# A change to a kernel

A Trainium2 kernel in raw Bass. Each change is traced through the code before it is run; then its result is given, and at the end why.

## The inputs

From the reference program:

~~~python
D_MODEL = 1024
BATCH = 1
SEQ = 512
DEPTH = 1
DEC_BATCH = 1
DEC_SEQ = 512
PAST_LEN = 128
GRID_W = 64
QBLK = 128
D_PLE = 256
EPS = 1e-6
H_A = 4
DH_A = 64
W_A = H_A * 2 * DH_A
H_B = 8
KV_B = 2
REP_B = H_B // KV_B
DH_B = 64
W_B = H_B * DH_B
ROPE_THETA = 10000.0
H_C = 8
DH_C = 64
W_C = H_C * DH_C
NA_ROWS = 8
NA_COLS = 16
T5_BUCKETS = 32
T5_MAX_DIST = 128
IN_SIZES = (
    2 * H_A * DH_A, 2 * H_A * DH_A, W_A, W_A,
    W_B, KV_B * DH_B, KV_B * DH_B, W_B,
    W_C, W_C, W_C, W_C,
    3 * D_MODEL,
)
IN_W = sum(IN_SIZES)
kernel_name = "hybrid_diff_gqa_natten_encoder"
_drawn_inputs = setup_inputs
def setup_inputs(seed: int = 0) -> dict:
    key = jax.random.key(seed)
    ks = jax.random.split(key, 20)
    f32 = jnp.float32
    def nrm(k, shape, scale):
        return jax.random.normal(k, shape, f32) * scale
    return {
        "x_prompt": nrm(ks[0], (BATCH, SEQ, D_MODEL), 1.0),
        "x_sample": nrm(ks[1], (DEC_BATCH, DEC_SEQ, D_MODEL), 1.0),
        "p_prompt": nrm(ks[2], (DEPTH, BATCH, SEQ, D_PLE), 1.0),
        "p_sample": nrm(ks[3], (DEPTH, DEC_BATCH, DEC_SEQ, D_PLE), 1.0),
        "t5_table": nrm(ks[4], (T5_BUCKETS, 2 * H_A), 0.2),
        "pre_norm_g": 1.0 + nrm(ks[5], (DEPTH, D_MODEL), 0.1),
        "w_in": nrm(ks[6], (DEPTH, D_MODEL, IN_W), D_MODEL ** -0.5),
        "lambda_qk": nrm(ks[7], (DEPTH, 4, DH_A), 0.1),
        "subln_g": 1.0 + nrm(ks[8], (DEPTH, 2 * DH_A), 0.1),
        "q_norm_g": 1.0 + nrm(ks[9], (DEPTH, DH_B), 0.1),
        "k_norm_g": 1.0 + nrm(ks[10], (DEPTH, DH_B), 0.1),
        "na_rpb": nrm(ks[11], (DEPTH, H_C, 2 * NA_ROWS - 1, 2 * NA_COLS - 1), 0.2),
        "w_branch_a": nrm(ks[12], (DEPTH, W_A, D_MODEL), W_A ** -0.5),
        "w_branch_b": nrm(ks[13], (DEPTH, W_B, D_MODEL), W_B ** -0.5),
        "w_branch_c": nrm(ks[14], (DEPTH, W_C, D_MODEL), W_C ** -0.5),
        "w_out": nrm(ks[15], (DEPTH, D_MODEL, D_MODEL), D_MODEL ** -0.5),
        "post_norm_g": 1.0 + nrm(ks[16], (DEPTH, D_MODEL), 0.1),
        "w_ple_proj": nrm(ks[17], (DEPTH, D_PLE, D_MODEL), D_PLE ** -0.5),
        "w_ple_gate": nrm(ks[18], (DEPTH, D_MODEL, D_MODEL), D_MODEL ** -0.5),
    }
def setup_inputs(seed=0):
    import zlib
    import numpy as np
    out = dict(_drawn_inputs(seed))
    spreads = {}
    factors = {'q_norm_g': 8.0, 'k_norm_g': 8.0, 'na_rpb': 3.795}
    for name, (base, spread) in spreads.items():
        noise = np.random.default_rng([zlib.crc32(name.encode()), seed]).standard_normal(out[name].shape)
        drawn = base * np.exp(spread * noise) if base else spread * noise
        out[name] = __import__('jax').numpy.asarray(drawn.astype(out[name].dtype))
    for name, factor in factors.items():
        out[name] = (out[name] * factor).astype(out[name].dtype)
    return out
~~~

## The kernel

This version passes the check below. Parts that the changes do not touch are left out, as marked.

~~~python
import concourse.bass as bass
from concourse import mybir
from contextlib import ExitStack
F32 = mybir.dt.float32
F32R = mybir.dt.float32r
ALU = mybir.AluOpType
ACT = mybir.ActivationFunctionType
AX = mybir.AxisListType
P = 128
D = 1024
KC = D // P
TOK = 1024
TILES = TOK // P
GROUPS = 2
SEQ = TOK // GROUPS
QT = SEQ // P
GRID_W = 64
ROWS = SEQ // GRID_W
CB = P // ROWS
HD = 64
UNITS = 4
D_PLE = 256
T5 = 32
REL = 2 * SEQ - 1
ZW = 16 * 6 + 64 * 7 + 16
WIN = (ROWS - 1) * GRID_W + 48
NBIAS = 7 * P
# ... lines 28 to 31 left out
LEAD = 8
# ... lines 33 to 35 left out
C_KEYS = [(0, 2), (0, 3), (1, 4), (2, 4)]
C_BIAS = [0, 2 * P, 2 * P, 5 * P]
N_A = 0
N_KQV = 16
N_MERGE = [19, 42, 74]
# ... lines 41 to 49 stand in the diff
    with ExitStack() as ctx:
        def sb(name, shape, dt=F32):
            return ctx.enter_context(nc.sbuf_tensor(name, shape, dt))
        def sem(name):
            return ctx.enter_context(nc.semaphore(name))
        h_hi = sb("h_hi", [P, KC, TOK], F32R)
        h_lo = sb("h_lo", [P, KC, TOK], F32R)
# ... lines 57 to 64 left out
        vg = sb("vg", [P, TOK])
# ... lines 66 to 68 left out
        tables = sb("tables", [P, 2 * NBIAS + ZW])
        w_hi = sb("w_hi", [P, 2, TOK], F32R)
        w_lo = sb("w_lo", [P, 2, TOK], F32R)
        stage = sb("stage", [P, 2, TOK])
# ... lines 73 to 76 left out
        ps = ctx.enter_context(nc.psum_tensor("ps", [P, 8, 512], F32))
        bias = tables[:, 0:2 * NBIAS].rearrange("p (e n) -> p e n", e=2)
# ... lines 79 to 84 stand in the diff
        ones2 = small[:, 4:6]
        lam_sum = small[:, 6:8]
        lam_exp = small[:, 8:10]
        x_ss = small[:, 16:24]
        x_rstd = small[:, 24:32]
# ... lines 90 to 92 left out
        const_in = sem("const_in")
        x_in = [sem(f"x_in{i}") for i in range(4)]
        lam_summed = sem("lambda_summed")
        lam_exped = sem("lambda_exp")
        ones_ready = sem("ones_ready")
        f_turned = sem("t5_bias_in_psum")
        f_saved = sem("t5_bias_in_sbuf")
        f_stored = sem("t5_bias_in_dram")
        raw_in = sem("raw_bias_in")
        raw_used = sem("raw_bias_spread")
        bias_ready = sem("bias_ready")
        w_in_slot = [sem("stage0_in"), sem("stage1_in")]
        w_hi_done = sem("w_hi_done")
        w_ready = sem("w_split")
        block_done = sem("block_done")
        x_sq = sem("x_squared")
        x_var = sem("x_variance")
        x_pow = sem("x_rstd_ready")
        x_scaled = sem("x_scaled")
        x_turned = sem("x_turned")
        h_hi_done = sem("h_hi_done")
        h_ready = sem("h_split")
        q_hi_done = sem("q_hi_done")
        q_ready = sem("q_split")
        k_hi_done = sem("k_hi_done")
        k_ready = sem("k_split")
        plain = sem("plain_saved")
        turned = sem("plain_turned")
        v_hi_done = sem("v_hi_done")
        v_ready = sem("v_split")
# ... lines 123 to 132 left out
        maxed = sem("max_ready")
# ... lines 134 to 144 left out
        y_ready = sem("y_written")
# ... lines 146 to 153 left out
        y_split = sem("y_split")
        mg_tanh = sem("merge_tanh_done")
        merged = sem("merged")
# ... lines 157 to 159 left out
        pool_entered = sem("gpsimd_entered")
        g_in = sem("post_gain_in")
# ... lines 162 to 167 stand in the diff
        r_pow = sem("out_rstd")
        x2_ready = sem("x2_ready")
        x2_copied = sem("x2_copied")
        x2_turned = sem("x2_turned")
# ... lines 172 to 181 left out
        banks = lambda b: ps[:, b:b + 2, :].rearrange("p b n -> p (b n)")
        flat = lambda t: t[:, :, :].rearrange("p a n -> p (a n)")
        x_row = lambda t: m[:, t, :, :].rearrange("p k q -> p (k q)")
        y_row = lambda i: y[:, bass.ds(i, 1), :].rearrange("p a n -> p (a n)")
        s_row = lambda slot: s[:, slot, :, :].rearrange("p e n -> p (e n)")
        m_tile = lambda t: m[:, bass.ds(t, 1), :, :].rearrange("p t k q -> p (t k q)")
        flat4 = lambda t: t[:, :, :, :].rearrange("p a b n -> p (a b n)")
        y_hi, y_lo = flat4(pt_hi), flat4(pt_lo)
        lhs = [(q_hi, q_lo), (k_hi, k_lo)]
        pg_parts = [(y_hi, y_lo), (h_hi[:, 0:4, :].rearrange("p a n -> p (a n)"), h_lo[:, 0:4, :].rearrange("p a n -> p (a n)"))]
        p_hi, p_lo = flat(v_hi), flat(v_lo)
# ... lines 193 to 198 stand in the diff
        RAW_ROW = [2 * NBIAS + ZW, P]
        def skewed(base, first, dims):
            return bass.AP(tensor=base.tensor, offset=base.offset + first, ap=dims)
# ... lines 202 to 205 left out
        def turned_probs(pt, j, near, both):
            g, qt = divmod(j, QT)
            lo, hi = C_KEYS[qt] if near else (0, QT)
# ... lines 209 to 220 left out
            def loop(self, i, per):
                self.start, self.per = self.base + self.n, per
                self.base, self.n = self.start + i * per, 0
            def leave(self, iterations):
                assert self.n == self.per, (self.n, self.per)
                self.base, self.n = self.start + iterations * self.per, 0
        block = ctx.enter_context(nc.Block())
        @block.sync
        def _(sp):
            def load_w(n, slot, src):
                sp.wait_ge(w_ready, LEAD + n - 1)
                sp.dma_start(stage[:, slot, 0:src.shape[-1]], src).then_inc(w_in_slot[slot], 16)
            def one(blocks, i):
                return blocks[bass.ds(i, 1)].rearrange("a p n -> (a p) n")
# ... lines 235 to 244 left out
            def load_rope(gain, swapped):
                sp.dma_start(rope_tab[:, 0:512], rope_cos).then_inc(rope_in, 16)
                sp.dma_start(rope_tab[:, 512:1024], rope_sin).then_inc(rope_in, 16)
                sp.dma_start(rope_tab[:, 1024:1152], gain.broadcast_to([P, P])).then_inc(rope_in, 16)
                sp.dma_start(rope_tab[:, 1152:1280], swapped.broadcast_to([P, P])).then_inc(rope_in, 16)
# ... lines 250 to 279 stand in the diff
                load_w(N_MERGE[0] + f, (N_MERGE[0] + f) % 2, w_gates[f])
            sp.wait_ge(roped, LEAD + 1)
# ... lines 282 to 289 left out
            with sp.Fori(0, UNITS) as i:
                for slot in range(4):
                    load_w(N_C + 4 * i + slot, slot % 2, one(w_qkvg_c, 4 * i + slot))
                    if slot % 2 == 1:
                        half = slot // 2
                        sp.wait_ge(rope_turned, LEAD + UNITS + 1)
                        sp.wait_ge(raw_used, LEAD + 8 + 2 * i + half)
                        row = rpb[bass.ds(2 * i + half, 1), :]
                        sp.dma_start(raw[:, 0:WIN], skewed(row, 0, [[GRID_W, ROWS], [1, CB], [1, WIN]])) \
# ... lines 299 to 308 stand in the diff
            sp.dma_start(p_raw, p_feat).then_inc(p_in, 16)
            for c in range(2):
                load_w(N_PG[0] + c, c, w_pg[c])
            with sp.Fori(1, TILES // 2) as i:
                for c in range(2):
                    load_w(N_PG[0] + 2 * i + c, c, one(w_pg, 2 * i + c))
                    sp.wait_ge(x2_ready, LEAD + 2 * i + c - 1)
                    sp.dma_start(y[:, c, :], one(x_tok, 2 * i + c)).then_inc(xr_in[c], 16)
# ... lines 317 to 336 left out
        def _(pool):
            steps = Steps(pool_step)
            def inv_sqrt(dst, src, signal):
                n = src.shape[-1]
                nc.gpsimd.tensor_tensor(dst, src, neg_half.broadcast_to([P, n]), ALU.pow).then_inc(signal, 1)
# ... lines 342 to 349 stand in the diff
                hi = w_hi[:, slot, 0:width] if hi is None else hi
                nc.gpsimd.tensor_tensor(dst, stage[:, slot, 0:width], f32(hi), ALU.subtract).then_inc(w_ready, 1)
            def split_merge(b, chunks):
# ... lines 353 to 357 left out
            with pool.Fori(0, UNITS) as i:
                split_w(N_A + 4 * i + 1, 1)
                pool.wait_ge(maxed, LEAD + 8 * i)
# ... lines 361 to 400 left out
            with pool.Fori(0, UNITS) as i:
                split_w(N_C + 4 * i + 1, 1)
                pool.wait_ge(maxed, LEAD + 8 * (2 * UNITS + i))
                for half in range(2):
                    pool.wait_ge(raw_in, 16 * 8 + 32 * i + 16 * half + 16)
                    first = 0
                    for kind, (t0, nt) in enumerate([(1, 2), (0, 3), (0, 2)]):
                        last = nc.gpsimd.tensor_tensor(
# ... lines 409 to 413 left out
                    last.then_inc(raw_used, 1)
                    pool.wait_ge(raw_used, LEAD + 8 + 2 * i + half + 1)
# ... lines 416 to 418 left out
            split_w(N_MERGE[2] + 1, 1)
# ... lines 420 to 435 stand in the diff
                    split_w(N_PG[1] + 2 * i + c, c, dst=pg_parts[1][1][:, cols], width=512,
                            hi=pg_parts[1][0][:, cols])
        @block.tensor
        def _(pe):
            mm = nc.tensor.matmul
            for signal in (f_turned, x_turned, block_done, turned, rope_turned, scores, p_turned, mixed,
                           ss_done, spread, r_done, x2_turned, pe_done):
                pe.sem_inc(signal, LEAD)
# ... lines 444 to 450 left out
            def project(n, slot, bank, chunks=range(KC)):
                if 0 in chunks:
                    pe.wait_ge(w_ready, LEAD + n + 1)
                for k in chunks:
                    done = project_part(slot, bank, k, k == 0, k == KC - 1)
                if KC - 1 in chunks:
                    done.then_inc(block_done, 1)
            def turn(src, bank, signal):
                for t in range(TILES):
                    done = nc.tensor.transpose(banks(bank)[:, t * P:(t + 1) * P], src[:, t * P:(t + 1) * P],
                                               ident[:, :])
                done.then_inc(signal, 1)
# ... lines 463 to 559 left out
            def merge_branch(b, f, n, slot):
# ... lines 561 to 570 left out
                done.then_inc(block_done, 1)
            def merge_rest(b):
# ... lines 573 to 576 left out
                with pe.Fori(1, KC // 2 - 1) as j:
                    for c in range(2):
                        f = 2 * j + c
                        merge_branch(b, f, n + 2 + 4 * j + 2 * c, slot)
# ... lines 581 to 600 stand in the diff
                n = N_A + 4 * i
                attend_qkv(i, i, n, False, False, GATE_SHARES_A, i, i, squares_taken)
                finish(i, False, False, lambda chunks: project(n + 4, 0, 4, chunks), lambda: project(n + 5, 1, 6))
# ... lines 604 to 609 left out
            pe.wait_ge(w_ready, LEAD + N_KQV + 2)
# ... lines 611 to 697 left out
            pe.wait_ge(merged, LEAD + 2 * KC)
# ... lines 699 to 707 left out
            finish(u, True, True, lambda chunks: project(N_MERGE[2], 0, 4, chunks), lambda: None)
            project(N_MERGE[2] + 1, 1, 6)
# ... lines 710 to 732 stand in the diff
                pe.wait_ge(x2_split, LEAD + t + 1)
                pe.wait_ge(o_ready, LEAD + t - 1)
                for k in range(KC):
                    for part, (a, w) in enumerate([(a_hi, g_hi), (a_hi, g_lo), (a_lo, g_hi)]):
# ... lines 737 to 750 stand in the diff
                with pe.Fori(0, TILES // 2 - 1) as i:
# ... lines 752 to 758 left out
                    turn_x2(last + 2, 0)
# ... lines 760 to 766 stand in the diff
            def split_w(n, slot, uses, dst=None, width=TOK):
                act.wait_ge(w_in_slot[slot], 16 * uses)
                if dst is None:
                    act.wait_ge(block_done, LEAD + n - 1)
                    dst = w_hi[:, slot, 0:width]
                nc.scalar.copy(dst, stage[:, slot, 0:width]).then_inc(w_hi_done, 1)
            def to_hi(dst, bank, scale, signal):
                nc.scalar.activation(dst, banks(bank), ACT.Copy, scale=scale).then_inc(signal, 1)
            def exp_probs(u, t, near, both):
                qt = t % QT
                lo, hi = C_KEYS[qt] if near else (0, QT)
                act.wait_ge(maxed, LEAD + 8 * u + t + 1)
# ... lines 779 to 881 left out
            def merge(b, split_out=None):
                n, slot = N_MERGE[b], N_MERGE[b] % 2
                uses = lambda k: (n + k) // 2 + 1
                def chunk(j, c):
                    k = 2 * c
                    split_w(n + 3 + k + 4 * j, 1 - slot, uses(3 + k) + 2 * j)
                    merge_tanh(b, 2 * j + c + 1, n + 1 + k + 4 * j, 1 - c)
                    split_w(n + 4 + k + 4 * j, slot, uses(4 + k) + 2 * j, width=512)
                for c in range(2):
                    chunk(0, c)
                with act.Fori(1, KC // 2 - 1) as j:
                    for c in range(2):
                        chunk(j, c)
                split_w(n + 15, 1 - slot, uses(15), width=512)
                merge_tanh(b, 7, n + 13, 1)
            act.wait_ge(f_turned, LEAD + 1)
# ... lines 898 to 912 stand in the diff
                n, uses = N_A + 4 * i, N_A // 2 + 2 + 2 * i
                attend_qkv(i, n, uses, False, False, 8, i + 1)
# ... lines 915 to 983 left out
            split_w(N_MERGE[2] + 2, 0, N_MERGE[2] // 2 + 2, width=512)
            merge_tanh(2, 0, N_MERGE[2], 0)
            for c in range(UNITS):
# ... lines 987 to 994 stand in the diff
                nc.scalar.activation(lhs[c][0][:, :], m_tile(2 * i + c), ACT.Copy, scale=0.5) \
                    .then_inc(mt_hi_done, 1)
            def out_tile(i, c, last):
                if c == 0:
                    m_hi(i, 1)
                elif not last:
# ... lines 1001 to 1022 stand in the diff
                nc.scalar.copy(p_hi[:, c * 256:(c + 1) * 256], p_raw[:, bass.ds((2 * i + c) * 256, 256)]) \
                    .then_inc(p_hi_done, 1)
            def embed(half, i, c, follow, copy):
# ... lines 1026 to 1030 left out
                if half == 0:
                    split_w(N_PG[1] + 2 * i + c, c, N_PG[1] // 2 + i + 1,
                            dst=pg_parts[1][0][:, bass.ds((2 * i + c) * 512, 512)], width=512)
                act.wait_ge(pe_done, LEAD + t + 1)
# ... lines 1035 to 1046 stand in the diff
                    embed(half, i, 1, (half, i + 1, 0), (half, i + 1, 1))
                embed(half, TILES // 2 - 1, 0, (half, TILES // 2 - 1, 1), (1, 0, 0) if half == 0 else None)
                embed(half, TILES // 2 - 1, 1, *([(1, 0, 0), (1, 0, 1)] if half == 0 else [None, None]))
        @block.vector
        def _(dve):
# ... lines 1052 to 1058 stand in the diff
                dve.sem_inc(signal, LEAD)
            def mean_square(ss, n, signal):
                nc.vector.tensor_scalar(ss, ss, 1.0 / n, EPS, ALU.mult, ALU.add).then_inc(signal, 1)
            def find_max(u, t, near, both):
                qt = t % QT
                lo, hi = C_KEYS[qt] if near else (0, QT)
                width = (hi - lo) * P
                dve.wait_ge(scores, LEAD + 8 * u + t + 1)
                st = stat[:, t % 2, :]
                if both and not near:
                    nc.vector.tensor_reduce(st[:, 2:4], ps[:, 4 + 2 * (t % 2):6 + 2 * (t % 2), :], AX.X, ALU.max,
                                            negate=True).then_inc(maxed, 1)
# ... lines 1071 to 1165 left out
            def split_y(b, c):
                dve.wait_ge(y_hi_done, LEAD + b * UNITS + c + 1)
                sub(y_lo[:, c * TOK:(c + 1) * TOK], y[:, c, :], y_hi[:, c * TOK:(c + 1) * TOK]).then_inc(y_split, 1)
            def merge_add(b, f, n, c):
                dve.wait_ge(mg_tanh, LEAD + b * KC + f + 1)
                dve.wait_ge(block_done, LEAD + n + 1)
                m_f = m[:, :, bass.ds(f, 1), :].rearrange("p t k q -> p t (k q)")
                by_tile = lambda ap: ap.rearrange("p (t q) -> p t q", t=TILES)
                if b == 0:
                    stt(out=m_f, in0=by_tile(s_row(c)), scalar=1.0, in1=by_tile(banks(2)), op0=ALU.add,
                        op1=ALU.mult).then_inc(merged, 1)
                else:
# ... lines 1178 to 1184 stand in the diff
                chunk(0, 0)
                if between:
                    between()
                chunk(0, 1)
                with dve.Fori(1, KC // 2 - 1) as j:
                    steps.loop(j - 1, 0 if b == 0 else 2)
# ... lines 1191 to 1201 stand in the diff
            steps.done(dve, nc.vector.tensor_scalar(subg, subg, 1.0 - LAMBDA_INIT, None, ALU.mult))
# ... lines 1203 to 1222 stand in the diff
                steps.loop(i, 8 + 8)
                dve.wait_ge(bias_ready, LEAD + i + 1)
# ... lines 1225 to 1341 left out
            finish(u, last, n, True, True, 5)
            for g in range(GROUPS):
# ... lines 1344 to 1350 stand in the diff
                    op0=ALU.mult, op1=ALU.subtract).then_inc(mt_ready, 1)
            def out_tile(i, c, last):
                if c == 0:
# ... lines 1354 to 1359 stand in the diff
                dve.wait_ge(g_in, 16)
                steps.done(dve, stt(out=s_row(c), in0=banks(2 * c), scalar=x_rstd[:, c:c + 1], in1=vg[:, :],
# ... lines 1362 to 1375 stand in the diff
                sub(lhs[c][1][:, :], banks(4 + 2 * c), lhs[c][0][:, :]).then_inc(x2_split, 1)
                dve.wait_ge(p_hi_done, LEAD + t + 1)
                sub(p_lo[:, c * 256:(c + 1) * 256], p_raw[:, bass.ds((2 * i + c) * 256, 256)],
                    p_hi[:, c * 256:(c + 1) * 256]).then_inc(p_split, 1)
            def embed(half, i, c, follow):
# ... lines 1381 to 1384 left out
                steps.done(dve, stt(out=e_tile(c), in0=e_tile(c), scalar=1.0, in1=ps[:, 2 + c, :], op0=ALU.add,
                                    op1=ALU.mult))
# ... lines 1387 to 1393 stand in the diff
                    embed(half, i, 0, (half, i, 1))
# ... lines 1395 to 1407 left out
def kernel(**inputs):
# ... lines 1409 to 1414 left out
    aq, ak, av, ag, bq, bk, bv, bg, cq, ck, cv, cg, mg = np.split(w_in, cuts, axis=1)
    def blocks(w, width):
        k = w.shape[0] // P
        return np.ascontiguousarray(
            w.reshape(k, P, -1, width).transpose(2, 1, 0, 3).reshape(-1, P, k * width))
    def zipped(*ws):
        return np.ascontiguousarray(np.stack([blocks(w, P) for w in ws], 1).reshape(-1, P, D))
# ... lines 1422 to 1427 left out
    queries_b, gates_b = blocks(bq[:, order], P), blocks(bg[:, order], P)
# ... lines 1429 to 1433 left out
    row = np.arange(SEQ) // GRID_W
# ... lines 1435 to 1447 left out
    for kind, start in enumerate([np.maximum(qcol - 8, 0), qcol - 8, np.minimum(qcol - 8, 0)]):
        inside = (rel_key[None] >= start[:, None]) & (rel_key[None] < start[:, None] + 16)
        mask[:, kind] = np.where(inside, 0.0, NEG)
# ... lines 1451 to 1458 stand in the diff
        w_branch=np.concatenate([blocks(f["w_branch_a"][0], P), blocks(f["w_branch_b"][0][order], P),
                                 blocks(f["w_branch_c"][0], P)]),
        w_out=np.ascontiguousarray(f["w_out"][0].reshape(KC, P, D)),
        w_pg=np.ascontiguousarray(f["w_ple_gate"][0].reshape(KC, P, 2, 512).transpose(2, 0, 1, 3)
                                  .reshape(2 * KC, P, 512)),
        w_pe=np.ascontiguousarray(f["w_ple_proj"][0].reshape(2, P, D)),
# ... lines 1465 to 1477 left out
    args = {name: nc.dram_tensor(f"in_{name}", a.shape, mybir.dt.from_np(a.dtype), kind="ExternalInput").ap()
            for name, a in data.items()}
    args["f_scratch"] = nc.dram_tensor("f_scratch", (8, TOK), F32, kind="Internal").ap()
    args["out"] = nc.dram_tensor("out", (TILES, P, D), F32, kind="ExternalOutput").ap()
# ... lines 1482 to 1485 left out
~~~

## The check

Each version is built for the chip and then run in the instruction-level simulator with its race detector on. The run must end, and the outputs must be finite and agree with the reference within bounds. A version can fail by a data race, a semaphore race, a deadlock, NaN or inf, wrong values, a read of memory that it has not written, or a refusal by the build. The simulator fills memory that was never written with NaN and refuses most reads of bytes that still belong to an earlier tile.

## Change 1, to the kernel above

~~~diff
--- before.py
+++ after.py
@@ -41,9 +41,10 @@
 N_B = 35
 N_C = 58
 N_OUT = 90
-N_PG = [N_OUT + KC, N_OUT + 2 * KC + 2]
-N_PE = N_OUT + 2 * KC
-def build_program(nc, w_qkvg_a, w_kqv_b, w_qg_b, w_qkvg_c, w_gates, w_branch, w_out, w_pg, w_pe,
+EARLY = KC - 2
+N_PG = [N_OUT + 2, N_OUT + KC + 4]
+N_PE = N_OUT + KC + 2
+def build_program(nc, w_qkvg_a, w_qg_b, w_qkvg_c, w_gates, w_branch, w_out, w_pg, w_pe,
                   x_tok, p_feat, t5_table, t5_onehot, lambda_rows, pre_g, post_g, subln_g,
                   rope_cos, rope_sin, q_g, q_g_swapped, k_g, k_g_swapped, rpb, c_mask, ident_in,
                   f_scratch, out):
@@ -79,6 +80,8 @@
         raw = tables[:, 2 * NBIAS:]
         rope_tab = tables[:, 0:1280]
         rope_buf = tables[:, 1280:1280 + TOK]
+        lambda_in = tables[:, 256:256 + 4 * HD]
+        copy_of_x = [tables[:, c * TOK:(c + 1) * TOK] for c in range(2)]
         neg_half = small[:, 0:1]
         lam = small[:, 1:2]
         subg = small[:, 2:3]
@@ -162,6 +165,11 @@
         xr_in = [sem("x_again0"), sem("x_again1")]
         mt_hi_done = sem("mt_hi_done")
         mt_ready = sem("mt_split")
+        out_w_in = [sem(f"w_out_in{k}") for k in range(EARLY)]
+        out_w_hi_done = sem("w_out_hi_done")
+        out_w_split = sem("w_out_split")
+        first_hi_done = sem("first_mt_hi_done")
+        first_ready = sem("first_mt_split")
         r_done = sem("out_projected")
         r_sq = sem("out_squared")
         r_var = sem("out_variance")
@@ -193,6 +201,9 @@
         p_raw = y[:, 2:4, :].rearrange("p a n -> p (a n)")
         o_tile = lambda c: y[:, c, 0:512]
         e_tile = lambda c: vg[:, c * 512:(c + 1) * 512]
+        out_early = [y[:, k, :] for k in range(UNITS)] + [vg[:, :], rope_buf]
+        FIRST = (KC - 1) * P
+        X_BANKS = [2, 6, 0]
         ones_sq = m[:, 7, 0, :]
         y_squares = [x_row(5)[:, 0:SEQ], x_row(6)[:, 0:SEQ]]
         diagonals = [x_row(c)[:, 0:SEQ] for c in range(4)]
@@ -250,30 +261,29 @@
             sp.dma_start(ident[:, :], ident_in).then_inc(const_in, 16)
             sp.dma_start(vg[:, :], pre_g.broadcast_to([P, D])).then_inc(const_in, 16)
             sp.dma_start(tables[0:T5, 0:8], t5_table).then_inc(const_in, 16)
-            sp.dma_start(stage[0:T5, 0, :], t5_onehot).then_inc(const_in, 16)
+            sp.dma_start(y[0:T5, 1, :], t5_onehot).then_inc(const_in, 16)
             sp.dma_start(subg, subln_g).then_inc(const_in, 16)
-            sp.dma_start(stage[:, 1, 0:4 * HD], lambda_rows.broadcast_to([P, 4 * HD])).then_inc(const_in, 16)
+            sp.dma_start(lambda_in, lambda_rows.broadcast_to([P, 4 * HD])).then_inc(const_in, 16)
             sp.dma_start(mask[:, :, :], c_mask).then_inc(const_in, 16)
             for c in range(4):
+                if c == 3:
+                    load_w(N_A, 0, w_qkvg_a[0])
                 sp.dma_start(m[:, 2 * c:2 * c + 2, :, :].rearrange("p t k q -> p t (k q)"),
                              x_tok[2 * c:2 * c + 2].rearrange("t p d -> p t d")).then_inc(x_in[c], 16)
+            load_w(N_A + 1, 1, w_qkvg_a[1])
             sp.wait_ge(f_saved, LEAD + 1)
             sp.dma_start(f_scratch, y[0:8, 0, :]).then_inc(f_stored, 16)
             sp.wait_ge(f_stored, 16)
-            sp.wait_ge(lam_summed, LEAD + 1)
             for c in range(2):
                 sp.sem_inc(o_stored[c], LEAD)
             with sp.Fori(0, UNITS) as i:
-                for slot in range(4):
-                    load_w(N_A + 4 * i + slot, slot % 2, one(w_qkvg_a, 4 * i + slot))
-                    if slot % 2 == 1:
-                        part = slot // 2
-                        sp.wait_ge(raw_used, LEAD + 2 * i + part)
-                        row = f_scratch[bass.ds(2 * i + part, 1), :]
-                        sp.dma_start(raw[:, 0:ZW], skewed(row, 0, [[GRID_W, ROWS], [1, CB], [1, ZW]])) \
-                            .then_inc(raw_in, 16)
-            for n in range(3):
-                load_w(N_KQV + n, n % 2, w_kqv_b[n])
+                for part in range(2):
+                    sp.wait_ge(raw_used, LEAD + 2 * i + part)
+                    row = f_scratch[bass.ds(2 * i + part, 1), :]
+                    sp.dma_start(raw[:, 0:ZW], skewed(row, 0, [[GRID_W, ROWS], [1, CB], [1, ZW]])).then_inc(raw_in, 16)
+                    for k in range(2):
+                        load_w(N_A + 4 * i + 2 + 2 * part + k, k, one(w_qkvg_a, 4 * i + 2 + 2 * part + k))
+            load_w(N_KQV + 2, 0, w_qkvg_a[N_KQV + 2])
             sp.wait_ge(maxed, LEAD + 8 * UNITS)
             load_rope(k_g, k_g_swapped)
             for f in range(2):
@@ -299,10 +309,14 @@
                             .then_inc(raw_in, 16)
             load_merge_start(2)
             load_merge_rest(2)
-            with sp.Fori(0, KC // 2) as i:
-                for slot in range(2):
-                    load_w(N_OUT + 2 * i + slot, slot, one(w_out, 2 * i + slot))
-            sp.wait_ge(merged, LEAD + 3 * KC)
+            sp.wait_ge(y_split, LEAD + 3 * UNITS)
+            sp.wait_ge(y_ready, LEAD + 6 * UNITS)
+            sp.wait_ge(maxed, LEAD + 24 * UNITS)
+            for k in range(EARLY):
+                sp.dma_start(out_early[k], w_out[k]).then_inc(out_w_in[k], 16)
+            for k in range(2):
+                load_w(N_OUT + k, k, w_out[EARLY + k])
+            sp.wait_ge(out_w_split, LEAD + EARLY)
             sp.dma_start(vg[:, :], post_g.broadcast_to([P, D])).then_inc(g_in, 16)
             for c in range(2):
                 sp.dma_start(y[:, c, :], x_tok[c]).then_inc(xr_in[c], 16)
@@ -342,8 +356,9 @@
             for signal in (raw_used, bias_ready, x_pow, head_pow, y_pow, r_pow, v_zeroed, w_ready, pool_step):
                 pool.sem_inc(signal, LEAD)
             steps.done(pool, nc.gpsimd.memset(neg_half, -0.5))
-            pool.wait_ge(x_var, LEAD + 1)
-            inv_sqrt(x_rstd, x_ss, x_pow)
+            for c in range(TILES // 2):
+                pool.wait_ge(x_var, LEAD + c + 1)
+                inv_sqrt(x_rstd[:, 2 * c:2 * c + 2], x_ss[:, 2 * c:2 * c + 2], x_pow)
             def split_w(n, slot, dst=None, width=TOK, hi=None):
                 pool.wait_ge(w_hi_done, LEAD + n + 1)
                 dst = w_lo[:, slot, 0:width] if dst is None else dst
@@ -420,16 +435,21 @@
             split_w(N_MERGE[2] + 2, 0, width=512)
             split_merge(2, range(0, KC - 2))
             split_w(N_MERGE[2] + 15, 1, width=512)
-            for k in range(KC):
-                split_w(N_OUT + k, k % 2, dst=h_lo[:, k, :], hi=h_hi[:, k, :])
-            with pool.Fori(0, TILES // 2) as i:
+            for k in range(2):
+                split_w(N_OUT + k, k, dst=h_lo[:, EARLY + k, :], hi=h_hi[:, EARLY + k, :])
+            def out_tile(i, c, last):
+                cols = bass.ds((2 * i + c) * 512, 512)
+                split_w(N_PG[0] + 2 * i + c, c, dst=y_lo[:, cols], width=512, hi=y_hi[:, cols])
+                if last:
+                    for k in range(2):
+                        split_w(N_PE + k, k, dst=w_lo[:, k, :])
+                pool.wait_ge(r_var, LEAD + 2 * i + c + 1)
+                inv_sqrt(x_rstd[:, c:c + 1], x_ss[:, c:c + 1], r_pow)
+            with pool.Fori(0, TILES // 2 - 1) as i:
                 for c in range(2):
-                    cols = bass.ds((2 * i + c) * 512, 512)
-                    split_w(N_PG[0] + 2 * i + c, c, dst=y_lo[:, cols], width=512, hi=y_hi[:, cols])
-                    pool.wait_ge(r_var, LEAD + 2 * i + c + 1)
-                    inv_sqrt(x_rstd[:, c:c + 1], x_ss[:, c:c + 1], r_pow)
+                    out_tile(i, c, False)
             for c in range(2):
-                split_w(N_PE + c, c, dst=w_lo[:, c, :])
+                out_tile(TILES // 2 - 1, c, c == 1)
             with pool.Fori(0, TILES // 2) as i:
                 for c in range(2):
                     cols = bass.ds((2 * i + c) * 512, 512)
@@ -581,20 +601,32 @@
                         merge_gate(b, f + 2, n + 3 + 4 * j + 2 * c, 1 - slot, c)
                 merge_branch(b, 6, n + 14, slot)
                 merge_branch(b, 7, n + 15, 1 - slot)
+            def first_product(g, chunks):
+                if 0 in chunks:
+                    pe.wait_ge(w_ready, LEAD + N_A + 1)
+                    pe.wait_ge(h_ready, LEAD + (g + 1) * QT)
+                for k in chunks:
+                    for part, (w, h) in enumerate([(w_hi, h_hi), (w_hi, h_lo), (w_lo, h_hi)]):
+                        done = mm(ps[:, 4 + g, :], w[:, 0, k * P:(k + 1) * P], h[:, k, g * SEQ:(g + 1) * SEQ],
+                                  start=k == 0 and part == 0, stop=k == KC - 1 and part == 2)
+                return done
             pe.wait_ge(const_in, 16 * 7)
             for c in range(2):
-                done = mm(ps[0:8, c, :], tables[0:T5, 0:8], stage[0:T5, 0, c * 512:(c + 1) * 512],
+                done = mm(ps[0:8, c, :], tables[0:T5, 0:8], y[0:T5, 1, c * 512:(c + 1) * 512],
                           start=True, stop=True)
             done.then_inc(f_turned, 1)
             for t in range(TILES):
                 pe.wait_ge(x_scaled, LEAD + t + 1)
-                if t == 3:
+                if t == 2:
                     pe.wait_ge(f_saved, LEAD + 1)
+                if t >= 3:
+                    pe.wait_ge(h_ready, LEAD + t - 2)
+                turn(x_row(t), X_BANKS[t % 3], x_turned)
                 if t >= 4:
-                    pe.wait_ge(h_ready, LEAD + t - 3)
-                turn(x_row(t), (2 + 2 * t) % 8, x_turned)
+                    first_product(0, range(2 * t - 8, 2 * t - 6))
             pe.wait_ge(h_ready, LEAD + TILES)
-            project(N_A, 0, 4)
+            done = first_product(1, range(KC))
+            done.then_inc(block_done, 1)
             project(N_A + 1, 1, 6)
             project(N_A + 2, 0, 0)
             with pe.Fori(0, UNITS - 1) as i:
@@ -710,23 +742,31 @@
             outputs_taken(3 * UNITS)
             merge_branch(2, 0, N_MERGE[2] + 2, 0)
             merge_rest(2)
-            with pe.Fori(0, TILES // 2) as i:
-                for c in range(2):
-                    a_hi, a_lo = lhs[c]
+            def out_tile(i, c):
+                a_hi, a_lo = lhs[c]
+                first = isinstance(i, int) and i == 0 and c == 0
+                if first:
+                    pe.wait_ge(out_w_split, LEAD + EARLY)
+                    pe.wait_ge(first_ready, LEAD + 1)
+                    pe.wait_ge(merged, LEAD + 3 * KC - 1)
+                else:
                     pe.wait_ge(mt_ready, LEAD + 2 * i + c + 1)
                     pe.wait_ge(x2_ready, LEAD + 2 * i + c - 1)
-                    for k in range(KC):
-                        pe.wait_ge(w_ready, LEAD + N_OUT + k + 1)
-                        for part, (a, w) in enumerate([(a_hi, h_hi), (a_hi, h_lo), (a_lo, h_hi)]):
-                            for nb in range(2):
-                                done = mm(ps[:, 2 * c + nb, :], a[:, k * P:(k + 1) * P],
-                                          w[:, k, nb * 512:(nb + 1) * 512],
-                                          start=k == 0 and part == 0, stop=k == KC - 1 and part == 2)
-                    done.then_inc(r_done, 1)
+                for k in range(KC):
+                    if first and k >= EARLY:
+                        pe.wait_ge(w_ready, LEAD + N_OUT + k - EARLY + 1)
+                    if first and k == KC - 1:
+                        pe.wait_ge(mt_ready, LEAD + 1)
+                    for part, (a, w) in enumerate([(a_hi, h_hi), (a_hi, h_lo), (a_lo, h_hi)]):
+                        for nb in range(2):
+                            done = mm(ps[:, 2 * c + nb, :], a[:, k * P:(k + 1) * P],
+                                      w[:, k, nb * 512:(nb + 1) * 512],
+                                      start=k == 0 and part == 0, stop=k == KC - 1 and part == 2)
+                done.then_inc(r_done, 1)
             def turn_x2(t, c):
                 pe.wait_ge(x2_copied, LEAD + t + 1)
                 pe.wait_ge(x2_split, LEAD + t - 1)
-                turn(s_row(c), 4 + 2 * c, x2_turned)
+                turn(copy_of_x[c], 4 + 2 * c, x2_turned)
             def embed(t, c, half):
                 a_hi, a_lo = lhs[c]
                 g_hi, g_lo = pg_parts[half]
@@ -737,14 +777,22 @@
                         mm(ps[:, c, :], a[:, k * P:(k + 1) * P], w[:, k * 512:(k + 1) * 512],
                            start=k == 0 and part == 0, stop=k == KC - 1 and part == 2)
                 pe.wait_ge(p_split, LEAD + t + 1)
+                pe.wait_ge(x2_ready, LEAD + TILES)
                 for k in range(2):
                     for part, (a, w) in enumerate([(p_hi, w_hi), (p_hi, w_lo), (p_lo, w_hi)]):
                         done = mm(ps[:, 2 + c, :], a[:, (2 * c + k) * P:(2 * c + k + 1) * P],
                                   w[:, k, half * 512:(half + 1) * 512],
                                   start=k == 0 and part == 0, stop=k == 1 and part == 2)
                 done.then_inc(pe_done, 1)
-            pe.wait_ge(x2_ready, LEAD + TILES)
+            for c in range(2):
+                out_tile(0, c)
+            with pe.Fori(1, TILES // 2 - 1) as i:
+                for c in range(2):
+                    out_tile(i, c)
+            out_tile(TILES // 2 - 1, 0)
             turn_x2(0, 0)
+            out_tile(TILES // 2 - 1, 1)
+            pe.wait_ge(x2_ready, LEAD + TILES - 1)
             for half in range(2):
                 pe.wait_ge(w_ready, LEAD + N_PG[half] + KC)
                 pe.wait_ge(w_ready, LEAD + N_PE + 2)
@@ -760,7 +808,7 @@
                 embed(last + 1, 1, half)
         @block.scalar
         def _(act):
-            for signal in (f_saved, x_sq, h_hi_done, lam_exped, w_hi_done, q_hi_done, k_hi_done, v_hi_done,
+            for signal in (f_saved, x_sq, h_hi_done, out_w_hi_done, first_hi_done, lam_exped, w_hi_done, q_hi_done, k_hi_done, v_hi_done,
                            plain, squared, exped, scaled, pt_hi_done, tanh_done, y_sq, y_hi_done, mg_tanh,
                            mt_hi_done, x2_copied, r_sq, x2_hi_done, p_hi_done, e_tanh):
                 act.sem_inc(signal, LEAD)
@@ -898,15 +946,19 @@
             nc.scalar.copy(y[0:8, 0, :], ps[0:8, 0:2, :].rearrange("p b n -> p (b n)")).then_inc(f_saved, 1)
             act.wait_ge(lam_summed, LEAD + 1)
             nc.scalar.activation(lam_exp, lam_sum, ACT.Exp).then_inc(lam_exped, 1)
-            for t in range(TILES):
+            def square_x(t):
                 act.wait_ge(x_in[t // 2], 16)
                 act.wait_ge(x_sq, LEAD + t - 1)
                 nc.scalar.activation(y[:, 2 + t % 2, :], x_row(t), ACT.Square, accum_out=x_ss[:, t:t + 1]) \
                     .then_inc(x_sq, 1)
+            for t in range(5):
+                square_x(t)
             for t in range(TILES):
+                if t + 5 < TILES:
+                    square_x(t + 5)
                 act.wait_ge(x_turned, LEAD + t + 1)
                 nc.scalar.copy(h_hi[:, :, t * P:(t + 1) * P],
-                               banks((2 + 2 * t) % 8).rearrange("p (k q) -> p k q", k=KC)).then_inc(h_hi_done, 1)
+                               banks(X_BANKS[t % 3]).rearrange("p (k q) -> p k q", k=KC)).then_inc(h_hi_done, 1)
             split_w(0, 0, 1)
             first_qkv(0, N_A, 1)
             with act.Fori(0, UNITS - 1) as i:
@@ -987,8 +1039,17 @@
                 split_y(2, c)
             merge(2)
             act.wait_ge(block_done, LEAD + N_MERGE[2] + 14)
-            for k in range(KC):
-                split_w(N_OUT + k, k % 2, (N_OUT + k) // 2 + 1, dst=h_hi[:, k, :])
+            for k in range(EARLY):
+                act.wait_ge(out_w_in[k], 16)
+                nc.scalar.copy(h_hi[:, k, :], out_early[k]).then_inc(out_w_hi_done, 1)
+            act.wait_ge(merged, LEAD + 3 * KC - 1)
+            nc.scalar.activation(lhs[0][0][:, 0:FIRST], x_row(0)[:, 0:FIRST], ACT.Copy, scale=0.5) \
+                .then_inc(first_hi_done, 1)
+            for k in range(2):
+                split_w(N_OUT + k, k, N_OUT // 2 + 1, dst=h_hi[:, EARLY + k, :])
+            act.wait_ge(merged, LEAD + 3 * KC)
+            nc.scalar.activation(lhs[0][0][:, FIRST:], x_row(0)[:, FIRST:], ACT.Copy, scale=0.5) \
+                .then_inc(mt_hi_done, 1)
             def m_hi(i, c):
                 act.wait_ge(r_done, LEAD + 2 * i + c - 1)
                 act.wait_ge(merged, LEAD + 3 * KC)
@@ -1001,22 +1062,21 @@
                     m_hi(i + 1, 0)
                 split_w(N_PG[0] + 2 * i + c, c, N_PG[0] // 2 + i + 1,
                         dst=y_hi[:, bass.ds((2 * i + c) * 512, 512)], width=512)
+                if last and c == 0:
+                    copy_x2(0, 0, 0)
+                    copy_x2(0, 0, 1)
+                if last and c == 1:
+                    for k in range(2):
+                        split_w(N_PE + k, k, N_PE // 2 + 1, dst=w_hi[:, k, :])
+                    turned_hi(0, 0, 0)
                 act.wait_ge(r_done, LEAD + 2 * i + c + 1)
                 act.wait_ge(x2_ready, LEAD + 2 * i + c - 1)
                 nc.scalar.activation(s_row(c), banks(2 * c), ACT.Square, accum_out=x_ss[:, c:c + 1]) \
                     .then_inc(r_sq, 1)
-            m_hi(0, 0)
-            with act.Fori(0, TILES // 2 - 1) as i:
-                for c in range(2):
-                    out_tile(i, c, False)
-            for c in range(2):
-                out_tile(TILES // 2 - 1, c, True)
-            for c in range(2):
-                split_w(N_PE + c, c, N_PE // 2 + 1, dst=w_hi[:, c, :])
             def turned_hi(half, i, c):
                 t = half * TILES + 2 * i + c
                 act.wait_ge(x2_turned, LEAD + t + 1)
-                act.wait_ge(r_done, LEAD + TILES)
+                act.wait_ge(r_done, LEAD + TILES - 1 + (0 if isinstance(t, int) and t == 0 else 1))
                 act.wait_ge(pe_done, LEAD + t - 1)
                 to_hi(lhs[c][0][:, :], 4 + 2 * c, 1.0, x2_hi_done)
                 act.wait_ge(p_in, 16)
@@ -1035,12 +1095,14 @@
                 act.wait_ge(o_ready, LEAD + t - 1)
                 nc.scalar.activation(e_tile(c), ps[:, c, :], ACT.Tanh, scale=0.5).then_inc(e_tanh, 1)
             def copy_x2(half, i, c):
-                act.wait_ge(x2_ready, LEAD + TILES)
+                act.wait_ge(x2_ready, LEAD + (TILES if not isinstance(i, int) or i or half else c + 1))
                 act.wait_ge(x2_turned, LEAD + half * TILES + 2 * i + c - 1)
-                nc.scalar.copy(s_row(c), m_tile(2 * i + c)).then_inc(x2_copied, 1)
-            copy_x2(0, 0, 0)
-            copy_x2(0, 0, 1)
-            turned_hi(0, 0, 0)
+                nc.scalar.copy(copy_of_x[c], m_tile(2 * i + c)).then_inc(x2_copied, 1)
+            with act.Fori(0, TILES // 2 - 1) as i:
+                for c in range(2):
+                    out_tile(i, c, False)
+            for c in range(2):
+                out_tile(TILES // 2 - 1, c, True)
             for half in range(2):
                 with act.Fori(0, TILES // 2 - 1) as i:
                     embed(half, i, 0, (half, i, 1), (half, i + 1, 0))
@@ -1052,7 +1114,7 @@
             steps = Steps(dve_step)
             sub = lambda out, whole, hi: nc.vector.tensor_tensor(out, whole, f32(hi), ALU.subtract)
             stt = nc.vector.scalar_tensor_tensor
-            for signal in (ones_ready, lam_summed, x_var, x_scaled, h_ready, q_ready, k_ready, v_ready,
+            for signal in (ones_ready, lam_summed, x_var, x_scaled, h_ready, out_w_split, first_ready, q_ready, k_ready, v_ready,
                            head_var, rotated, roped, maxed, lam_scale, normed, pt_ready, gate_ready, y_ready, ss_saved, a_var,
                            diag_ready, y_normed, y_split, merged, mt_ready, r_var, x2_ready, x2_split,
                            p_split, o_ready, dve_step):
@@ -1178,7 +1240,7 @@
                     steps.done(dve, stt(out=s_row(c), in0=s_row(c), scalar=1.0, in1=banks(2), op0=ALU.add,
                                         op1=ALU.mult))
                     nc.vector.tensor_tensor(m_f, m_f, by_tile(s_row(c)), ALU.add).then_inc(merged, 1)
-            def merge(b, between=None):
+            def merge(b, between=None, before_6=None, before_7=None):
                 n, slot = N_MERGE[b], N_MERGE[b] % 2
                 def chunk(j, c):
                     merge_add(b, 2 * j + c, n + 2 + 2 * c + 4 * j, c)
@@ -1191,11 +1253,15 @@
                     for c in range(2):
                         chunk(j, c)
                 steps.leave(KC // 2 - 2)
+                if before_6:
+                    before_6()
                 merge_add(b, 6, n + 14, 0)
+                if before_7:
+                    before_7()
                 merge_add(b, 7, n + 15, 1)
             dve.wait_ge(const_in, 16 * 7)
             steps.done(dve, nc.vector.memset(ones2, 1.0))
-            rows = stage[:, 1, 0:4 * HD].rearrange("p (a b d) -> p a b d", a=2, b=2)
+            rows = lambda_in.rearrange("p (a b d) -> p a b d", a=2, b=2)
             prod = s[:, 0, 0, 0:2 * HD].rearrange("p (a d) -> p a d", a=2)
             steps.done(dve, nc.vector.tensor_tensor(prod, rows[:, :, 0, :], rows[:, :, 1, :], ALU.mult))
             nc.vector.tensor_reduce(lam_sum, prod, AX.X, ALU.add).then_inc(lam_summed, 1)
@@ -1203,20 +1269,26 @@
             dve.wait_ge(lam_exped, LEAD + 1)
             steps.done(dve, nc.vector.tensor_tensor(lam, lam_exp[:, 0:1], lam_exp[:, 1:2], ALU.subtract))
             steps.done(dve, nc.vector.tensor_scalar(lam, lam, LAMBDA_INIT, None, ALU.add))
-            dve.wait_ge(x_sq, LEAD + TILES)
-            mean_square(x_ss, D, x_var)
-            dve.wait_ge(x_pow, LEAD + 1)
             def h_lo_part(t):
                 dve.wait_ge(h_hi_done, LEAD + t + 1)
-                sub(h_lo[:, :, t * P:(t + 1) * P], banks((2 + 2 * t) % 8).rearrange("p (k q) -> p k q", k=KC),
+                sub(h_lo[:, :, t * P:(t + 1) * P], banks(X_BANKS[t % 3]).rearrange("p (k q) -> p k q", k=KC),
                     h_hi[:, :, t * P:(t + 1) * P]).then_inc(h_ready, 1)
-            for t in range(TILES):
-                stt(out=x_row(t), in0=x_row(t), scalar=x_rstd[:, t:t + 1], in1=vg[:, :], op0=ALU.mult,
-                    op1=ALU.mult).then_inc(x_scaled, 1)
-                if t >= 2:
-                    h_lo_part(t - 2)
-            for t in range(TILES - 2, TILES):
-                h_lo_part(t)
+            def mean_square_x(c):
+                dve.wait_ge(x_sq, LEAD + 2 * c + 2)
+                mean_square(x_ss[:, 2 * c:2 * c + 2], D, x_var)
+            mean_square_x(0)
+            for c in range(TILES // 2):
+                dve.wait_ge(x_pow, LEAD + c + 1)
+                for t in range(2 * c, 2 * c + 2):
+                    stt(out=x_row(t), in0=x_row(t), scalar=x_rstd[:, t:t + 1], in1=vg[:, :], op0=ALU.mult,
+                        op1=ALU.mult).then_inc(x_scaled, 1)
+                if c + 1 < TILES // 2:
+                    mean_square_x(c + 1)
+                if c >= 1:
+                    h_lo_part(2 * c - 2)
+                    h_lo_part(2 * c - 1)
+            h_lo_part(TILES - 2)
+            h_lo_part(TILES - 1)
             dve.wait_ge(f_stored, 16)
             first_qkv(0, N_A, 0)
             with dve.Fori(0, UNITS - 1) as i:
@@ -1344,7 +1416,19 @@
                 take_y(u, last, g, False)
             for c in range(UNITS):
                 split_y(2, c)
-            merge(2)
+            def out_w_lo(chunks):
+                for k in chunks:
+                    dve.wait_ge(out_w_hi_done, LEAD + k + 1)
+                    sub(h_lo[:, k, :], out_early[k], h_hi[:, k, :]).then_inc(out_w_split, 1)
+            def first_lo():
+                out_w_lo(range(4, EARLY))
+                dve.wait_ge(first_hi_done, LEAD + 1)
+                stt(out=lhs[0][1][:, 0:FIRST], in0=x_row(0)[:, 0:FIRST], scalar=0.5,
+                    in1=f32(lhs[0][0][:, 0:FIRST]), op0=ALU.mult, op1=ALU.subtract).then_inc(first_ready, 1)
+            merge(2, before_6=lambda: out_w_lo(range(4)), before_7=first_lo)
+            dve.wait_ge(mt_hi_done, LEAD + 1)
+            stt(out=lhs[0][1][:, FIRST:], in0=x_row(0)[:, FIRST:], scalar=0.5, in1=f32(lhs[0][0][:, FIRST:]),
+                op0=ALU.mult, op1=ALU.subtract).then_inc(mt_ready, 1)
             def m_lo(i, c):
                 dve.wait_ge(mt_hi_done, LEAD + 2 * i + c + 1)
                 stt(out=lhs[c][1][:, :], in0=m_tile(2 * i + c), scalar=0.5, in1=f32(lhs[c][0][:, :]),
@@ -1354,6 +1438,8 @@
                     m_lo(i, 1)
                 elif not last:
                     m_lo(i + 1, 0)
+                if last and c == 1:
+                    turned_lo(0, 0, 0)
                 dve.wait_ge(r_sq, LEAD + 2 * i + c + 1)
                 mean_square(x_ss[:, c:c + 1], D, r_var)
                 dve.wait_ge(r_pow, LEAD + 2 * i + c + 1)
@@ -1362,14 +1448,6 @@
                                     op0=ALU.mult, op1=ALU.mult))
                 dve.wait_ge(xr_in[c], 16 * (i + 1))
                 nc.vector.tensor_tensor(m_tile(2 * i + c), s_row(c), y[:, c, :], ALU.add).then_inc(x2_ready, 1)
-            m_lo(0, 0)
-            with dve.Fori(0, TILES // 2 - 1) as i:
-                steps.loop(i, 2)
-                for c in range(2):
-                    out_tile(i, c, False)
-            steps.leave(TILES // 2 - 1)
-            for c in range(2):
-                out_tile(TILES // 2 - 1, c, True)
             def turned_lo(half, i, c):
                 t = half * TILES + 2 * i + c
                 dve.wait_ge(x2_hi_done, LEAD + t + 1)
@@ -1387,7 +1465,13 @@
                 dve.wait_ge(o_stored[c], LEAD + 16 * (half * (TILES // 2) + i))
                 stt(out=o_tile(c), in0=e_tile(c), scalar=0.5, in1=m_tile(2 * i + c)[:, half * 512:(half + 1) * 512],
                     op0=ALU.mult, op1=ALU.add).then_inc(o_ready, 1)
-            turned_lo(0, 0, 0)
+            with dve.Fori(0, TILES // 2 - 1) as i:
+                steps.loop(i, 2)
+                for c in range(2):
+                    out_tile(i, c, False)
+            steps.leave(TILES // 2 - 1)
+            for c in range(2):
+                out_tile(TILES // 2 - 1, c, True)
             for half in range(2):
                 with dve.Fori(0, TILES // 2 - 1) as i:
                     steps.loop(i, 2)
@@ -1451,8 +1535,7 @@
     rpb = np.zeros((8, 2 * ROWS - 1, 64), np.float32)
     rpb[:, :, 16:47] = f["na_rpb"][0][:, ::-1, ::-1]
     data = dict(
-        w_qkvg_a=zipped(aq, ak, av, ag),
-        w_kqv_b=np.stack([blocks(bk, P)[0], queries_b[0], blocks(bv, P)[0]]),
+        w_qkvg_a=np.concatenate([zipped(aq, ak, av, ag), blocks(bk, P), queries_b[0:1], blocks(bv, P)]),
         w_qg_b=np.stack([queries_b[1], gates_b[0], queries_b[2], gates_b[1], queries_b[3], gates_b[2], gates_b[3]]),
         w_qkvg_c=zipped(cq, ck, cv, cg),
         w_gates=blocks(mg, P),
~~~

### Trace

1. Hunks in order.
 - Constants: `EARLY` = 6, `N_PG` = [92, 102], `N_PE` = 100; `w_kqv_b` is dropped.
 - Views: `lambda_in` = tables columns 256:512; `copy_of_x` = tables columns 0:1024 and 1024:2048; `out_early` = four y rows, vg and `rope_buf`; `X_BANKS` = [2, 6, 0].
 - New semaphores: `out_w_in`, `out_w_hi_done`, `out_w_split`, `first_hi_done`, `first_ready`.
 - SP: the one-hot moves to `y[0:T5, 1, :]` and lambda to tables; blocks 0 and 1 load early; the branch A loop is rotated; six w_out rows load directly.
 - GpSimd: inverse square root per pair of tiles; two w_out splits; the w_pe split moves into the last out tile.
 - PE: `first_product`, interleaved with the x transposes; `out_tile`; `turn_x2` reads `copy_of_x`.
 - ScalarE: squares interleaved with the h_hi copies; early w_out copies; `copy_x2` moved.
 - VectorE: mean squares per pair; `out_w_lo`, `first_lo`, with hooks in `merge`.
 - Host: `w_qkvg_a` concatenated to 19 blocks.

2. SP start. `load_w(N_A, 0, ...)` waits w_ready >= 8 + 0 - 1 = 7, and block 1 waits for 8. Both are met by GpSimd's opening `pool.sem_inc(signal, LEAD)`. Stage no longer holds the one-hot or the lambda rows, so nothing there needs the removed `sp.wait_ge(lam_summed, LEAD + 1)`.

3. Does removing that wait expose `lambda_in`, which lies in the bias columns? GpSimd spreads the bias for unit 0 after `split_w(N_A + 4 * i + 1, 1)`, which waits w_hi_done >= 10. ScalarE raises that semaphore beyond the opening 8 only after its own `act.wait_ge(lam_summed, LEAD + 1)`. The raw DMA touches columns from 1792, outside 256:512. This overlap is ordered.

4. Branch A loop. Old order: loads 0, 1, raw 0, loads 2, 3, raw 1, loads 4, 5. New order at i = 0: raw row 0, loads 2, 3, raw row 1, loads 4, 5, with 0 and 1 issued earlier. A middle trip, i = 1, loads 6, 7, 8, 9. The last, i = 3, loads 14, 15, 16, 17, and block 18 follows. The concatenation gives 16 zipped blocks, then bk, query 0 and bv at 16, 17, 18, matching the old stack. Slots keep the parity of n, so the `w_in_slot` counts hold.

5. Norm pipeline. ScalarE squares tiles 0..4, then at t = 0, 1, 2 squares tiles 5, 6, 7. VectorE's `mean_square_x(2)` needs x_sq 14, given by tile 5 before ScalarE waits for any transpose. `mean_square_x(3)` needs x_sq 16, given by tile 7 at ScalarE's t = 2, after the copies of tiles 0 and 1. Those need only x_turned 10. The squares and scales therefore form no cycle.

6. Transpose banks: t = 0, 1, 2, 3, 4 use pairs 2-3, 6-7, 0-1, 2-3, 6-7. For t = 2, `pe.wait_ge(f_saved, LEAD + 1)` protects the T5 result in banks 0-1. For t = 3, h_ready >= 9 frees pair 2-3; for t = 4, h_ready >= 10 frees 6-7. `first_product` writes bank 4 for g = 0 and bank 5 for g = 1, both outside the three pairs.

7. Can `first_product` start where it is placed? After transposing tile 4, PE calls `first_product(0, range(0, 2))`. Chunk 0 is included, so PE executes `pe.wait_ge(w_ready, LEAD + N_A + 1)`, that is w_ready >= 9, then h_ready >= 12.
 - h_ready 12 is reachable: h_lo for tiles 2 and 3 follows the scaling of tiles 4 and 5, and their h_hi copies need x_turned 11 and 12, already issued.
 - w_ready 9 is one increment beyond the opening 8. GpSimd's `split_w` gives it with `.then_inc(w_ready, 1)` after `pool.wait_ge(w_hi_done, LEAD + n + 1)`, so w_hi_done >= 9 for n = 0.

8. Who raises w_hi_done to 9? ScalarE's `split_w` does, through `.then_inc(w_hi_done, 1)`. Its first printed call for block 0 is `split_w(0, 0, 1)`, placed after the whole `for t in range(TILES)` loop. The context from the f_saved copy to that call is printed continuously, and no weight copy stands earlier in it. Omitted lines before it belong to helper definitions as far as their surroundings show.

9. Values at the stop. In that loop ScalarE executes `act.wait_ge(x_turned, LEAD + t + 1)`. It passes t = 4 with x_turned 13, then at t = 5 wants 14. Only PE's transpose of tile 5 supplies 14, and in PE's stream that stands after the wait on w_ready 9. So PE waits for GpSimd, GpSimd for ScalarE's block 0 copy, ScalarE for PE's transpose 5.

10. Could PE move transpose 5 ahead of its wait? The Trainium skill's TensorE page says MATMULs stay in program order and only LDWEIGHTS may be pulled forward; a PE transpose is a MATMUL. The early SP load supplies only `w_in_slot[0]`, not w_hi_done. The old code asked for `project(N_A, 0, 4)` only after all eight transposes, so no such cycle existed there.

11. Remaining places, briefly. `out_early` overwrites y, vg and `rope_buf` after waits on y_split, y_ready and maxed. vg is reloaded after `out_w_split` reaches LEAD + 6. In `first_lo`, VectorE waits for `first_hi_done`, which follows merged 31 on ScalarE; VectorE has raised that by chunk 6, before `before_7`. ScalarE waits for merged 32 only after raising it. No cycle shows there, and execution would not get that far.

12. The dependency in steps 7 to 9 holds on every schedule: PE at w_ready 9, GpSimd at w_hi_done 9, ScalarE at x_turned 14, each waiting on the next. The forecast is a hang during the opening transposes, before any output is written.

Verdict before the run: it deadlocks (chance of passing: 3 in 100).

### Result

The version deadlocked.

~~~text
DeadlockException: Deadlock detected!
simulate(): machine quiescent with 12 timeline(s) still parked — deadlock:
  Core 0: ACT waits for PE, PE waits for PL, PL waits for ACT.
  The program has branches, so an instruction said to be still to come may never run.
  Core 0: ACT is stuck at I-5634 (TensorCopy, kernel.py:960): x_turned (Sem123) is 13 and must be >= 14. PE I-943 (Matmult, kernel.py:480) would add 1, but comes 15 instructions after I-927, where PE is stuck; 2 more instructions would add to it.
  Core 0: PE is stuck at I-927 (EventSemaphore, just before kernel.py:610): w_split (Sem117) is 8 and must be >= 9. PL I-537 (TensorTensor, kernel.py:366) would add 1, but PL is stuck at it; 43 more instructions would add to it.
  Core 0: PL is stuck at I-537 (TensorTensor, kernel.py:366): w_hi_done (Sem116) is 8 and must be >= 9. ACT I-5641 (TensorCopy, ke
~~~

## Trying a fix

Steps 7 to 9 hold: the message shows PE at `w_split` 8 wanting 9, PL at `w_hi_done` 8 wanting 9, ACT at `x_turned` 13 wanting 14. ScalarE must split block 0 before t = 5; t = 3, just after the last square, delays no square.

~~~diff
--- before.py
+++ after.py
@@ -957,8 +957,9 @@
                 if t + 5 < TILES:
                     square_x(t + 5)
+                elif t + 5 == TILES:
+                    split_w(0, 0, 1)
                 act.wait_ge(x_turned, LEAD + t + 1)
                 nc.scalar.copy(h_hi[:, :, t * P:(t + 1) * P],
                                banks(X_BANKS[t % 3]).rearrange("p (k q) -> p k q", k=KC)).then_inc(h_hi_done, 1)
-            split_w(0, 0, 1)
             first_qkv(0, N_A, 1)
             with act.Fori(0, UNITS - 1) as i:
~~~

At t = 3 ScalarE's copy needs only the early DMA and `block_done` 7, already met. `x_sq` 16 was given at t = 2, so GpSimd can finish its four inverse roots and raise `w_ready` to 9; PE then reaches transpose 5. The number and order of weight copies stay as they were. The remaining risk is a fault hidden behind the hang, most likely in the early w_out loads or the moved x2 copies, where left-out lines matter. Chance of passing: 77 in 100.

The patched version passed the check.

The run confirms the forecast: with block 0 split at t = 3 the hang is gone and nothing behind it fails; it was not run on a chip. This cures the fault and keeps `first_product` between the transposes. "ScalarE must split block 0 before t = 5" is too strong: starting `first_product` after all eight transposes would also break the cycle, but give up that overlap. The early w_out and x2 hunks were not tested alone.

## Why change 1 failed

The rule, from code and message, is that a wait cannot be met by an instruction that stands, directly or through other engines, behind that same wait. Before the change, PE first needed block 0 in `project(N_A, 0, 4)`, after all eight transposes, so ScalarE's late `split_w(0, 0, 1)` blocked nothing. A chip would hang too: the Trainium skill's page on hangs lists unsatisfiable semaphore waits as a cause (not run).

The trace in hindsight. The forecast before the first run was right, and for the true cause. Steps 7 to 9 decided it, and their values equal the message. Step 8 judged that the unprinted lines before the `f_saved` copy hold no block 0 copy, and the message settles this through the value of `w_hi_done`. Step 3 rested partly on left-out lines, because branch A's bias spread is not printed. Step 11's places lie beyond the stop, so the first run says nothing of them; the patched version keeps them unchanged and passes the check.

To carry over. When a change moves a consumer earlier in one engine's stream, between steps that another engine answers, follow each of its waits back to the instruction that raises it. Check that no engine in that chain first waits for something the moved consumer now stands in front of.
